# A change to a kernel

A Trainium2 kernel in raw Bass. Each change is traced through the code before it is run; then its result is given, and at the end why.

## The inputs

From the reference program:

~~~python
D_MODEL = 1024
BATCH = 1
SEQ = 256
DEPTH = 2
GRID_W = 64
CTX_LEN = 256
HEAD_DIM = 64
MIX_WIDTH = D_MODEL
FOURIER_GROUPS = 4
FOURIER_WIDTH = MIX_WIDTH // 4
FOURIER_GROUP_DIM = FOURIER_WIDTH // FOURIER_GROUPS
GQA_HEADS = (MIX_WIDTH // 2) // HEAD_DIM
GQA_KV_HEADS = GQA_HEADS // 4
NA_HEADS = (MIX_WIDTH // 4) // HEAD_DIM
NA_WIN_H = 8
NA_WIN_W = 16
Q_BLOCK = 128
ROPE_THETA = 10000.0
ROPE_PAIRS_PER_AXIS = HEAD_DIM // 4
D_FF = 256 * math.ceil(8 * D_MODEL / 3 / 256)
N_BRANCHES = 3
N_MOD = 9
EPS = 1e-6
GQA_Q_WIDTH = GQA_HEADS * HEAD_DIM
GQA_KV_WIDTH = GQA_KV_HEADS * HEAD_DIM
NA_WIDTH = NA_HEADS * HEAD_DIM
PROJ_SPLITS = tuple(int(v) for v in np.cumsum([FOURIER_WIDTH, GQA_Q_WIDTH, GQA_KV_WIDTH, GQA_KV_WIDTH, NA_WIDTH, NA_WIDTH, NA_WIDTH]))
IN_PROJ_WIDTH = PROJ_SPLITS[-1] + N_BRANCHES * D_MODEL
kernel_name = "hybrid_gated_mixer_dit_block"
_drawn_inputs = setup_inputs
def setup_inputs(seed: int = 0) -> dict:
    key = jax.random.key(seed)
    ks = jax.random.split(key, 24)
    f32 = jnp.float32
    L, D = DEPTH, D_MODEL
    def w(k, shape, fan_in, gain=1.0):
        return (gain * fan_in ** -0.5) * jax.random.normal(k, shape, f32)
    def g(k, shape):
        return 1.0 + 0.02 * jax.random.normal(k, shape, f32)
    return {
        "x": jax.random.normal(ks[0], (BATCH, SEQ, D), f32),
        "c": jax.random.normal(ks[1], (BATCH, D), f32),
        "ctx": jax.random.normal(ks[2], (BATCH, CTX_LEN, D), f32),
        "c_ctx": jax.random.normal(ks[3], (D,), f32),
        "mod_w": w(ks[4], (L, D, N_MOD * D), D, 0.5),
        "mod_b": 0.01 * jax.random.normal(ks[5], (L, N_MOD * D), f32),
        "norm_ffn1": g(ks[6], (L, D)),
        "ffn1_w_in": w(ks[7], (L, D, 2 * D_FF), D),
        "ffn1_w_out": w(ks[8], (L, D_FF, D), D_FF),
        "norm_mix": g(ks[9], (L, D)),
        "w_in": w(ks[10], (L, D, IN_PROJ_WIDTH), D),
        "q_norm": g(ks[11], (L, HEAD_DIM)),
        "k_norm": g(ks[12], (L, HEAD_DIM)),
        "na_rpb": 0.1 * jax.random.normal(ks[13], (L, NA_HEADS, 2 * NA_WIN_H - 1, 2 * NA_WIN_W - 1), f32),
        "w_fourier": w(ks[14], (L, FOURIER_WIDTH, D), FOURIER_WIDTH),
        "w_gqa_out": w(ks[15], (L, GQA_Q_WIDTH, D), GQA_Q_WIDTH),
        "w_na_out": w(ks[16], (L, NA_WIDTH, D), NA_WIDTH),
        "w_o": w(ks[17], (L, D, D), D),
        "norm_ffn2": g(ks[18], (L, D)),
        "ffn2_w_in": w(ks[19], (L, D, 2 * D_FF), D),
        "ffn2_w_out": w(ks[20], (L, D_FF, D), D_FF),
        "final_norm": g(ks[21], (D,)),
    }
def setup_inputs(seed=0):
    import zlib
    import numpy as np
    out = dict(_drawn_inputs(seed))
    spreads = {}
    factors = {'mod_b': 5.071,
     'norm_ffn1': 8.0,
     'norm_mix': 8.0,
     'q_norm': 8.0,
     'k_norm': 8.0,
     'na_rpb': 8.0,
     'norm_ffn2': 8.0,
     'final_norm': 2.756}
    for name, (base, spread) in spreads.items():
        noise = np.random.default_rng([zlib.crc32(name.encode()), seed]).standard_normal(out[name].shape)
        drawn = base * np.exp(spread * noise) if base else spread * noise
        out[name] = __import__('jax').numpy.asarray(drawn.astype(out[name].dtype))
    for name, factor in factors.items():
        out[name] = (out[name] * factor).astype(out[name].dtype)
    return out
~~~

## The kernel

This version passes the check below. Parts that the changes do not touch are left out, as marked.

~~~python
from contextlib import ExitStack
import numpy as np
import concourse.bass as bass
from concourse import mybir
F32 = mybir.dt.float32
F32R = mybir.dt.float32r
ALU = mybir.AluOpType
ACT = mybir.ActivationFunctionType
AX_X = mybir.AxisListType.X
P = 128
D = 1024
DC = D // P
SEQ = 256
CTX = 256
TOK = SEQ + CTX
TT = SEQ // P
DEPTH = 2
GRID_W = 64
ROWS = SEQ // GRID_W
HD = 64
KV_HEADS = 2
GQA_CHUNKS = 4
NA_HEADS = 4
# ... lines 24 to 31 left out
COL_F, COL_Q, COL_K, COL_V = 0, 256, 768, 896
COL_NQ, COL_NK, COL_NV, COL_GATE = 1024, 1280, 1536, 1792
MG = 512
MK = 4
MGC = MG // P
# ... lines 37 to 42 stand in the diff
        self.nu, self.steps, self.kd = len(kd), steps, kd
        self.w = w or [1] * len(kd)
        self.g0 = plan["g"]
        self.base = list(plan["loaded"])
        for q in range(steps * self.nu):
            plan["loaded"][(self.g0 + q) % RING] += 16 * self.w[q % self.nu]
        plan["g"] += steps * self.nu
    def at(self, j, c, i=0, per=0):
        q = self.nu * c + j
        slot = (self.g0 + q) % RING
        if self.steps == 1:
            same = [self.w[jj] for jj in range(j + 1) if (j - jj) % RING == 0]
            return slot, self.g0 + q, self.base[slot] + 16 * sum(same)
        turns = self.nu * per // RING
        return slot, self.g0 + q + self.nu * per * i, self.base[slot] + 16 * self.w[j] * (q // RING + 1 + turns * i)
def build(nc, t, out):
    ctx = ExitStack()
    sem = {}
    def S(name):
        if name not in sem:
            sem[name] = ctx.enter_context(nc.semaphore(name))
        return sem[name]
    def place(st, name, shape, dt=F32):
        return st.enter_context(nc.sbuf_tensor(name, shape, dt))
    def sb(name, shape, dt=F32):
        return place(ctx, name, shape, dt)
# ... lines 69 to 71 left out
    QK = [0, 1, 4, 5, 6]
# ... lines 73 to 114 left out
    def jobs(l):
        streams = (0,) if l == DEPTH - 1 else (0, 1)
        return ([("g", c, up, s) for c in range(GQA_CHUNKS) for s in streams for up in (0, 1)]
                + [("n", c, up, s) for c in range(2) for s in streams for up in (0, 1)])
    def between(l):
        nk0, nk1, nq0, nq1, nv0, nv1 = (("head", FILL0 + i) for i in range(6))
        g0, g1, g2 = (("gate", j) for j in range(3))
        if l == DEPTH - 1:
            return [([nk0], [nk1]), ([nq0], [nq1]), ([nv0], [("vt", 1)]), ([nv1], [("vt", 2)]), ([g0], []), ([g1], []), ([g2], [])]
        return [([nk0], [nk1]), ([], []), ([nq0], []), ([], []), ([nq1], []), ([], []),
                ([nv0], [("vt", 1)]), ([nv1], [("vt", 2)]), ([g0], []), ([], []), ([g1], []), ([], []), ([g2], [])]
    def fillers(l):
        return [u for a, b in between(l) for u in a + b if u[0] in ("head", "gate")]
    job0, z0 = [0], [0]
# ... lines 129 to 141 stand in the diff
    sq = sb("sq", [P, 2, TOK])
    ssq = sb("ssq", [P, TOK])
    root = sb("root", [P, TOK])
    rstd = sb("rstd", [P, TOK])
    tmp = sb("tmp", [P, 4, TOK])
    mod_part = sb("mod_part", [P, MG])
    ident = sb("ident", [P, P])
    ones_mean = sb("ones_mean", [P, P])
    ones_f = sb("ones_f", [P, P])
    ones_r = sb("ones_r", [P, P], F32R)
    rope_swap = sb("rope_swap", [P, P])
    vec = sb("vec", [P, DEPTH, V_ROWS])
    sil = sb("sil", [P, DC, 32])
    modcol = sb("modcol", [P, DEPTH, 2, MODC])
    colA = sb("colA", [P, 6, 2, DC])
    colB = sb("colB", [P, 6, 2, DC])
    colG = sb("colG", [P, 6, 2, DC])
    eps_col = sb("eps_col", [P, 1])
    shift_sum = sb("shift_sum", [P, 2, 2])
    gq = sb("gq", [P, DEPTH])
    smax = sb("smax", [P, 2, 2])
    rsum = sb("rsum", [P, 2, 2])
    rstd_col = sb("rstd_col", [P, 2 * TT])
    row_sq = sb("row_sq", [P, 2 * TT])
    rrec = sb("rrec", [P, 2, 2])
    sb("pad", [P, 136])
    with ExitStack() as st:
        h_hi = place(st, "h_hi", [P, FH, TOK], F32R)
        h_lo = place(st, "h_lo", [P, FH, TOK], F32R)
        sg = place(st, "sg", [P, 2, TOK])
        hf = place(st, "hf", [P, 2, TOK])
        mod_w = place(st, "mod_w", [P, 2, WIDE])
# ... lines 174 to 179 stand in the diff
        cat_hi = place(st, "cat_hi", [P, DC, TOK], F32R)
        cat_lo = place(st, "cat_lo", [P, DC, TOK], F32R)
        with ExitStack() as st2:
            qk = place(st2, "qk", [P, 1 + GQA_CHUNKS, TOK])
            nqk = place(st2, "nqk", [P, 4, TOK])
            Vn = place(st2, "Vn", [P, 4, 3 * P])
            bias = place(st2, "bias", [P, TT, NA_HEADS, SEQ])
            with ExitStack() as st3:
                probs = place(st3, "probs", [P, 2, 2, TOK])
                pT = place(st3, "pT", [P, 2, 4, SEQ])
            with ExitStack() as st3:
                fT = place(st3, "fT", [P, 2, TOK])
                Zs = place(st3, "Zs", [P, 2, 4, 2 * P])
                dft_chan = place(st3, "dft_chan", [P, 2 * P])
                dft_tok = place(st3, "dft_tok", [P, 2, TT, SEQ])
# ... lines 195 to 206 left out
    bank = ctx.enter_context(nc.psum_tensor("bank", [P, 8, 512], F32))
# ... lines 208 to 214 left out
    def wait(eng, s, value):
        if not (isinstance(value, int) and value <= 0):
            eng.wait_ge(s, value)
# ... lines 218 to 233 left out
    def finished(ph, j, c, i=0, per=0):
        return ph.at(j, c, i, per)[1] + 1
    def ffn_step(l, f, half):
        return ((2 * l + f - 1) * 2 + half) * FH
    def out_step(l, f, half=0):
        return DC + l * 5 * DC + {1: half * DC, 0: 2 * DC, 2: (3 + half) * DC}[f]
    def x_count(k):
        l, w = divmod(k - 1, 3)
# ... lines 242 to 244 left out
    def phase_of(k):
        l, w = divmod(k, 3)
        return phases[((l, 1, "in", 0), (l, "head"), (l, 2, "in", 0))[w]]
    def bodies_of_mods(l, f, part, half):
        parts = BG_PARTS.get((l, f), {})
        if (part, half) not in parts:
            return None
        names = list(parts)
        first = BG_BASE[l, f] + sum(parts[o] for o in names[:names.index((part, half))])
        lead = 1 if part == "in" and half == 0 and norm_of(l, f) else 0
# ... lines 255 to 262 stand in the diff
        sp.dma_start(ident[:], t["c_ident"]).then_inc(ident_loaded, 16)
        sp.dma_start(vec_rows[:], t["vec_rows"]).then_inc(vec_loaded, 16)
        for s in range(2):
            rows = (t["x"], t["ctx"])[s]
            sp.dma_start(tok_rows[:, TT * s:TT * s + TT, :], rows.rearrange("(a p) d -> p a d", p=P)).then_inc(rows_loaded[s], 16)
        def load(ph, srcs, j, c, i=0, per=0):
            slot, g, _ = ph.at(j, c, i, per)
            wait(sp, S("w_lo_ready"), (g - RING + 1) * 2)
            for p0, p1, k0, k1, src in srcs:
                sp.dma_start(w_raw[p0:p1, slot, k0:k1, :], src).then_inc(w_loaded[slot], 16)
# ... lines 273 to 285 left out
        for key in order:
# ... lines 287 to 309 left out
            elif key[1] == "head":
                w = t["w_in"][l].rearrange("(k p) c -> p k c", p=P)
                for idx, (kind, col) in enumerate(HEAD):
                    if kind == "q":
                        srcs = [(0, P, 0, DC, w[:, :, COL_Q + HD * h:COL_Q + HD * h + HD]) for h in (col, col + GQA_CHUNKS)]
                        slot, g, _ = ph.at(idx, 0)
                        wait(sp, S("w_lo_ready"), (g - RING + 1) * 2)
                        for up in (0, 1):
                            sp.dma_start(w_raw[:, slot, :, HD * up:HD * up + HD], srcs[up][4]).then_inc(w_loaded[slot], 16)
                    else:
                        load(ph, [(0, P, 0, DC, w[:, :, col:col + P])], idx, 0)
            elif key[1] == "gate":
# ... lines 322 to 325 left out
                def body(i):
                    for j in range(3):
                        load(ph, [(0, P, 0, DC, w[:, :, bass.ds(COL_GATE + j * D + i * P, P)])], j, 0, i, 1)
                    cols = bass.ds(i * P, P)
# ... lines 330 to 345 left out
    def _(pool):
        for dst, name in ((head_mean, "c_head_mean"), (rope_swap, "c_rope_swap"), (band, "c_band")):
            pool.dma_start(dst[:], t[name]).then_inc(const_loaded, 16)
        pool.memset(ones_mean[:], 1.0 / D).then_inc(S("ones_set"), 1)
# ... lines 350 to 352 left out
        def lo(ph, j, c, i=0, per=0):
            slot, g, _ = ph.at(j, c, i, per)
            n = ph.kd[j]
            pool.wait_ge(S("w_hi_ready"), g + 1)
            for k0, k1 in ((0, LO_SPLIT), (LO_SPLIT, n)):
                pool.tensor_tensor(w_lo[:, slot, k0:k1, :], w_raw[:, slot, k0:k1, :], w_hi[:, slot, k0:k1, :].bitcast(F32),
                                   ALU.subtract).then_inc(S("w_lo_ready"), 1)
# ... lines 360 to 380 left out
    def _(act):
        def hi(ph, j, c, i=0, per=0):
            slot, g, loaded = ph.at(j, c, i, per)
            n = ph.kd[j]
            act.wait_ge(w_loaded[slot], loaded)
            wait(act, S("w_used"), g - RING + 1)
            act.activation(w_hi[:, slot, 0:n, :], w_raw[:, slot, 0:n, :], ACT.Copy).then_inc(S("w_hi_ready"), 1)
        def first_hi(key):
            ph = phases[key]
            for q in range(2):
                hi(ph, q % ph.nu, q // ph.nu)
# ... lines 392 to 394 left out
        def square_at(M, Q, par, m, n):
            act.wait_ge(S("x_done"), M + 1)
            wait(act, S("ssq_added"), Q - 1)
            act.activation(sq[:, par, 0:n], x[:, bass.ds(m, 1), 0:n].rearrange("p a n -> p (a n)"), ACT.Square).then_inc(S("sq_ready"), 1)
        def first_scaled(k, m, i=0):
# ... lines 400 to 406 stand in the diff
        def root_of(k):
            n = norm_tokens(k) // P
            act.wait_ge(S("ms_ready"), k)
            act.activation(root[:, 0:n], bank[:, 4, 0:n], ACT.Sqrt, bias=eps_col[:, 0:1]).then_inc(S("root_ready"), 1)
        def norm(k, key=None):
            n = norm_tokens(k)
            if k:
                ph = phases[key]
                root_of(k)
                for q in (2, 3):
                    hi(ph, q % ph.nu, q // ph.nu)
            for d in range(DC):
                if k == 0 and d == DC // 2:
                    for G in range(2, N_START):
# ... lines 421 to 440 stand in the diff
            for par in range(2):
                for at, l, col, n in wide_parts(s):
                    w = t["mod_w"][l].rearrange("(k p) c -> p k c", p=P)
                    act.dma_start(mod_w[:, par, at:at + n], w[:, 2 * b + par, col:col + n]).then_inc(mod_loaded[par], 16)
        def copy_mod(G):
            act.wait_ge(S("mod_mm"), 2 * G + 2)
            wait(act, S("mod_turned"), G)
            act.activation(mod_part[:], bank[:, 6, :], ACT.Copy).then_inc(S("mod_copied"), 1)
        def ffn(l, f):
# ... lines 450 to 458 left out
            for half in (0, 1):
# ... lines 460 to 462 left out
                s0 = ffn_step(l, f, half)
                def silu(s, c, i=0):
                    act.wait_ge(S("w_used"), finished(phases[l, f, "in", half], 1, c, i, 2))
                    b = (s0 + c) % 2
                    wait(act, S("h_prod"), s0 + s - 1)
                    act.activation(sg[:, b, 0:n], bank[:, 2 * b + 1, 0:n], ACT.Silu).then_inc(S("silu_ready"), 1)
                def first_silu():
                    act.wait_ge(S("gate_scaled"), 2 * l + f - 1)
                    for v in range(n // SEQ):
                        cols = slice(SEQ * v, SEQ * v + SEQ)
# ... lines 473 to 510 left out
                bodies(act, DC // 2 - 1, body, mods, peel=half == 1 and nxt == 1)
                body(DC // 2 - 1, tail=True)
        act.wait_ge(S("vec_ready"), 1)
        act.wait_ge(S("sil_cleared"), 1)
        act.activation(sil[:, :, 0:2].rearrange("p k v -> p v k"), vec[:, 0, V_C:V_C + 2 * DC].rearrange("p (v k) -> p v k", v=2),
# ... lines 516 to 522 stand in the diff
        act.activation(root[:, 0:2 * TT], row_sq[:], ACT.Sqrt, bias=eps_col[:, 0:1], scale=1.0 / D).then_inc(S("root_ready"), 1)
        first_hi(order[0])
        for G in range(2):
            copy_mod(G)
# ... lines 527 to 539 stand in the diff
                act.activation(head_sq(c, n), qk[:, c, 0:n], ACT.Square).then_inc(S("qk_sq"), 1)
            def root_head(c):
                n = head_tokens(l, HEAD[QK[c]][0])
                act.wait_ge(S("qk_ms"), 5 * l + c + 1)
                wait(act, S("qk_normed"), 5 * l + c)
                act.activation(root[:, 0:n], bank[:, 4, 0:n], ACT.Sqrt, bias=eps_col[:, 0:1]).then_inc(S("qk_root"), 1)
            def copy_head(idx, dst, at):
                n = head_tokens(l, HEAD[idx][0])
                act.wait_ge(S("w_used"), finished(ph, idx, 0))
                return act.activation(dst[:, 0:n], bank[:, at, 0:n], ACT.Copy, scale=HD ** -0.5 if HEAD[idx][0] == "nq" else 1.0)
            def hi_ahead(idx):
                if idx < len(HEAD):
                    hi(ph, idx, 0)
# ... lines 553 to 580 left out
            def exps(q):
                kind, c, up, s = js[q]
                J = job0[l] + q
                keys = TOK if s == 0 else CTX
                act.wait_ge(S("max_ready"), J + 1)
                wait(act, S("pt_ready"), J - 1)
                for b in range(TT):
                    last = act.activation(probs[:, J % 2, b, 0:keys], bank[:, 2 * (J % 2) + b, 0:keys], ACT.Exp,
                                          bias=smax[:, J % 2, b:b + 1], accum_out=rsum[:, J % 2, b:b + 1])
                last.then_inc(S("exp_done"), 1)
            def copy_pt(q):
                J = job0[l] + q
                kind, c, up, s = js[q]
                act.wait_ge(S("pt_ready"), J + 1)
                wait(act, S("o_ready"), J // 2)
                src = bank[:, 5, :].rearrange("p (k t) -> p k t", k=2)
                dst = pT[:, J % 2, 2:4, :] if s == 0 else pT[:, J % 2, 1:2, :]
                act.activation(dst, src if s == 0 else src[:, 0:1, :], ACT.Copy).then_inc(S("pt_act"), 1)
            def evict(u):
# ... lines 600 to 604 left out
                elif kind == "gate":
                    n = late_tokens(l)
                    act.wait_ge(S("qk_normed"), 5 * (l + 1))
                    act.wait_ge(S("w_used"), finished(phases[l, "gate"], at, 0, 0, 1))
                    act.activation(first_sig(at, n), bank[:, 7, 0:n], ACT.Copy).then_inc(S("fill_copied"), 1)
# ... lines 610 to 625 left out
            def gate(i, j):
                act.wait_ge(S("w_used"), finished(ph, j, 0, i, 1))
                wait(act, S("prod_done"), DC * l + i)
# ... lines 629 to 662 left out
        act.activation(root[:, 0:TT], bank[:, 4, 0:TT], ACT.Sqrt, bias=eps_col[:, 0:1]).then_inc(S("root_ready"), 1)
        act.wait_ge(S("row_rstd"), 1)
        for a in range(TT):
            act.wait_ge(S("yt_first"), a + 1)
            act.activation(y_rows[:, a, 0:512], bank[:, 2 * a, :], ACT.Copy, scale=rstd[:, a:a + 1]).then_inc(S("y_rows_act"), 1)
    @block.vector
    def _(dve):
        chain = [0]
        def link(ins):
            chain[0] += 1
            ins.then_inc(S("dve_chain"), 1)
            dve.wait_ge(S("dve_chain"), chain[0])
        def columns_norm(k, d0=0, d1=DC):
# ... lines 676 to 678 left out
            both = lambda cols: cols.unsqueeze(1).to_broadcast([P, 2, d1 - d0])
            gain = vec[:, l, V_N1 + DC * w + d0:V_N1 + DC * w + d1]
            dve.tensor_tensor(colB[:, k, :, d0:d1], modcol[:, l, :, b0:b1], both(vec[:, l, b0:b1]), ALU.add)
            link(dve.tensor_tensor(colA[:, k, :, d0:d1], modcol[:, l, :, a0:a1], both(vec[:, l, a0:a1]), ALU.add))
            link(dve.scalar_tensor_tensor(out=colA[:, k, :, d0:d1], in0=colA[:, k, :, d0:d1], scalar=1.0, in1=both(gain),
# ... lines 684 to 691 stand in the diff
            for v in range(2):
                o = 3 * DC * w + 2 * DC
                link(dve.tensor_tensor(colG[:, k, v, :], modcol[:, l, v, o:o + DC], vec[:, l, o:o + DC], ALU.add))
                if w != 1:
                    link(dve.tensor_scalar(colG[:, k, v, :], colG[:, k, v, :], 0.5, None, ALU.mult))
        def add_squares(Q, par, n):
            dve.wait_ge(S("sq_ready"), Q + 1)
            wait(dve, S("ssq_added"), Q)
            dve.tensor_tensor(ssq[:, 0:n], ssq[:, 0:n], sq[:, par, 0:n], ALU.add).then_inc(S("ssq_added"), 1)
# ... lines 701 to 707 stand in the diff
        def rstd_of(k):
            n = norm_tokens(k)
            tiles = n // P
            dve.wait_ge(S("root_ready"), k + 1)
            link(dve.reciprocal(rstd_col[:, 0:tiles], root[:, 0:tiles]))
            dve.tensor_tensor(rstd[:, 0:n].rearrange("p (a t) -> p a t", t=P), ident[:].unsqueeze(1).to_broadcast([P, tiles, P]),
                              rstd_col[:, 0:tiles].unsqueeze(2).to_broadcast([P, tiles, P]), ALU.mult).then_inc(S("rstd_diag"), 1)
            dve.wait_ge(S("rstd_spread"), k + 1)
        def norm(k):
# ... lines 717 to 719 left out
            def scale(d):
                if d >= 3:
                    dve.wait_ge(S("u_ready"), DC * k + d - 2)
                for v in range(n // SEQ):
                    cols = slice(SEQ * v, SEQ * v + SEQ)
                    last = dve.scalar_tensor_tensor(out=tmp[:, d % 3, cols], in0=x[:, d, cols], scalar=colA[:, k, v, d:d + 1],
                                                    in1=bank[:, 5, cols], op0=ALU.mult, op1=ALU.mult)
                last.then_inc(S("t_ready"), 1)
            scale(0)
            for d in range(DC):
                q = DC * k + d
                halfway = k == 0 and d == DC // 2 - 1
                if d + 1 < DC and not halfway:
                    scale(d + 1)
# ... lines 734 to 751 stand in the diff
            dve.tensor_reduce(modcol[:, layer, :, bass.ds(group * MGC, MGC)], parts, AX_X, ALU.add).then_inc(S("mod_kept"), 1)
        def wide_extract(mods, i):
            if not (mods and i in mods and wide_of(mods[i])[1] == DC // 2 - 1):
                return
            G = mods[i]
            dve.wait_ge(S("mod_mm"), 2 * G + 2)
            link(dve.transpose(mod_part[:], bank[:, 6, :]))
            rows = mod_part[:].rearrange("p (a r) -> p r a", r=32)[:, 0:2]
            parts = wide_parts(wide_of(G)[0])
            for at, l, col, n in parts:
                last = dve.tensor_copy(modcol[:, l, :, col // P:(col + n) // P], rows[:, :, at // P:(at + n) // P])
                if at + n < WIDE:
                    link(last)
            last.then_inc(S("mod_kept"), 1)
        def update(done, b, m, k, n):
            dve.wait_ge(S("w_used"), done)
            for v in range(n // SEQ):
                cols = slice(SEQ * v, SEQ * v + SEQ)
                xs = x[:, bass.ds(m, 1), cols].rearrange("p a n -> p (a n)")
# ... lines 771 to 773 left out
        def ffn(l, f):
# ... lines 775 to 777 left out
            for half in (0, 1):
                s0 = ffn_step(l, f, half)
                mods = bodies_of_mods(l, f, "in", half)
                def hidden(s, c):
                    b = (s0 + c) % 2
                    dve.wait_ge(S("silu_ready"), s0 + s + 1)
                    dve.tensor_tensor(hf[:, b, 0:n], bank[:, 2 * b, 0:n], sg[:, b, 0:n], ALU.mult).then_inc(S("h_prod"), 1)
                    split_hidden(s, b)
                def split_hidden(s, b):
                    dve.wait_ge(S("h_prod"), s0 + s + 1)
                    hs = h_hi[:, bass.ds(s, 1), 0:n].rearrange("p a n -> p (a n)")
                    dve.tensor_copy(hs, hf[:, b, 0:n]).then_inc(S("h_hi_done"), 1)
                    dve.wait_ge(S("h_hi_done"), s0 + s + 1)
                    dve.tensor_tensor(h_lo[:, bass.ds(s, 1), 0:n].rearrange("p a n -> p (a n)"), hf[:, b, 0:n],
                                      hs.bitcast(F32), ALU.subtract).then_inc(S("h_ready"), 1)
# ... lines 793 to 800 stand in the diff
                        last = dve.scalar_tensor_tensor(out=hf[:, b, cols], in0=hf[:, b, cols], scalar=shift_sum[:, 0, v:v + 1],
                                                        in1=sg[:, b, cols], op0=ALU.add, op1=ALU.mult)
                    last.then_inc(S("h_prod"), 1)
                    split_hidden(0, b)
                def body(i):
                    start = half == 0 and isinstance(i, int) and i == 0
# ... lines 807 to 814 left out
                if half == 0:
                    dve.wait_ge(S("mod_kept"), wide_done(l, (3 if f == 1 else 9) * D))
                    columns_gate(k)
                else:
                    if k < 5:
                        dve.wait_ge(S("mod_kept"), wide_done(nxt // 3, (nxt % 3 * 3 + 2) * D))
# ... lines 821 to 824 left out
                def body(i):
                    for c in range(2):
                        update(finished(phases[l, f, "out", half], 1, c, i, 2), 4 + c, c + i * 2, k, n)
                        if half == 1:
# ... lines 829 to 831 left out
                            else:
                                m = c + i * 2
                                dve.wait_ge(S("x_done"), m0 + m + 1)
                                dve.tensor_scalar(y_cols(bass.ds(m, 1)), x[:, bass.ds(m, 1), 0:SEQ].rearrange("p a n -> p (a n)"),
                                                  vec[:, 0, bass.ds(V_FIN + m, 1)], None, ALU.mult).then_inc(S("y_ready_t"), 1)
# ... lines 837 to 843 left out
        dve.tensor_copy(vec[:], bank[:, 6, 0:DEPTH * V_ROWS].rearrange("p (l r) -> p l r", l=DEPTH)).then_inc(S("vec_ready"), 1)
# ... lines 845 to 857 left out
        for l in range(DEPTH):
            ffn(l, 1)
            k = norm_of(l, 0)
            norm(k)
            def raw(c):
                idx = QK[c]
# ... lines 864 to 870 stand in the diff
                    last.then_inc(S("qk_raw"), 1)
                else:
                    dve.tensor_copy(qk[:, c, 0:n], bank[:, idx % 4, 0:n]).then_inc(S("qk_raw"), 1)
            def head_norm(c):
# ... lines 875 to 877 left out
                link(dve.reciprocal(rstd[:, 0:n], root[:, 0:n]))
                dve.scalar_tensor_tensor(out=qk[:, c, 0:n], in0=qk[:, c, 0:n], scalar=gain, in1=rstd[:, 0:n],
                                         op0=ALU.mult, op1=ALU.mult).then_inc(S("qk_normed"), 1)
            def rope(c):
# ... lines 882 to 885 left out
                dve.tensor_tensor(qk[:, c, 0:SEQ], ssq[:, SEQ:TOK], ssq[:, 0:SEQ], ALU.add).then_inc(S("qk_ready"), 1)
# ... lines 887 to 898 left out
            def to_cat(src, c):
                link(dve.tensor_copy(cat_hi[:, c, 0:n], src))
                dve.tensor_tensor(cat_lo[:, c, 0:n], src, cat_hi[:, c, 0:n].bitcast(F32), ALU.subtract).then_inc(S("cat_ready"), 1)
            js = jobs(l)
            per = 2 if l == DEPTH - 1 else 4
            def maximum(q):
                kind, c, up, s = js[q]
                J = job0[l] + q
# ... lines 907 to 913 left out
                dve.tensor_scalar(smax[:, J % 2, :], smax[:, J % 2, :], -1.0, None, ALU.mult).then_inc(S("max_ready"), 1)
# ... lines 915 to 934 left out
            def normalise(q):
                kind, c, up, s = js[q]
                J = job0[l] + q
# ... lines 938 to 944 left out
            def copy_pt(q):
                kind, c, up, s = js[q]
                J = job0[l] + q
                dve.wait_ge(S("pt_ready"), J + 1)
                wait(dve, S("o_ready"), J // 2)
                src = bank[:, 4, :].rearrange("p (k t) -> p k t", k=2)
                dst = pT[:, J % 2, 0:2, :] if s == 0 else pT[:, J % 2, 0:1, :]
                dve.tensor_copy(dst, src if s == 0 else src[:, 0:1, :]).then_inc(S("pt_dve"), 1)
            def finish(p):
                if (2 * p + 2) % per == 0:
                    dve.wait_ge(S("o_ready"), job0[l] // 2 + p + 1)
# ... lines 956 to 976 left out
            def body(i):
                dve.wait_ge(S("sig_ready"), 3 * MG0 + 3 + i * 3)
                dve.wait_ge(S("w_used"), finished(phases[key], 3, 0, i, 1))
# ... lines 980 to 984 left out
                dve.tensor_tensor(tmp[:, 3, 0:n], tmp[:, 0, 0:n], tmp[:, 1, 0:n], ALU.add).then_inc(S("sum_step"), 1)
                dve.wait_ge(S("sum_step"), 2 * MG0 + 1 + i * 2)
                dve.tensor_tensor(tmp[:, 3, 0:n], tmp[:, 3, 0:n], tmp[:, 2, 0:n], ALU.add).then_inc(S("sum_step"), 1)
                dve.wait_ge(S("sum_step"), 2 * MG0 + 2 + i * 2)
                ms = mg_hi[:, bass.ds(i, 1), 0:n].rearrange("p a n -> p (a n)")
                dve.tensor_copy(ms, tmp[:, 3, 0:n]).then_inc(S("mg_hi_done"), 1)
                dve.wait_ge(S("mg_hi_done"), MG0 + 1 + i)
                dve.tensor_tensor(mg_lo[:, bass.ds(i, 1), 0:n].rearrange("p a n -> p (a n)"), tmp[:, 3, 0:n],
                                  ms.bitcast(F32), ALU.subtract).then_inc(S("mg_ready"), 1)
# ... lines 994 to 1006 left out
        dve.wait_ge(S("root_ready"), 3 * DEPTH + 1)
        dve.reciprocal(rstd[:, 0:TT], root[:, 0:TT]).then_inc(S("row_rstd"), 1)
        dve.wait_ge(S("row_rstd"), 1)
        for a in range(TT):
            dve.wait_ge(S("yt_last"), a + 1)
            dve.tensor_scalar(y_rows[:, a, 512:D], bank[:, 2 * a + 1, :], rstd[:, a:a + 1], None, ALU.mult).then_inc(S("y_rows_dve"), 1)
    @block.tensor
    def _(pe):
        def products(ph, j, c, i, per, dst, hi_, lo_, k0, n, start, stop, k_wait=None):
            slot, g, _ = ph.at(j, c, i, per)
            nk = ph.kd[j]
            for kk in range(nk):
                if kk in (0, LO_SPLIT):
                    pe.wait_ge(S("w_lo_ready"), g * 2 + (2 if kk else 1))
                if k_wait:
                    k_wait(k0 + kk)
# ... lines 1023 to 1031 stand in the diff
            for (j, c) in units:
                slot, g, _ = ph.at(j, c)
                slots.append(slot)
                goals.append(g * 2)
            if early:
                pe.wait_ge(S("shift_ready"), k)
            for kk in range(DC):
                if kk in (0, LO_SPLIT):
                    pe.wait_ge(S("w_lo_ready"), max(goals) + (2 if kk else 1))
                if early:
# ... lines 1042 to 1065 stand in the diff
            def half_pair(c, kk0, between=()):
                slots = []
                for j in range(2):
                    slot, g, _ = ph.at(j, c)
                    pe.wait_ge(S("w_lo_ready"), g * 2 + (2 if kk0 else 1))
                    slots.append(slot)
                for kk in range(kk0, kk0 + DC // 2):
                    pe.wait_ge(S("u_ready"), kk + 1)
                    for j, s in enumerate(slots):
                        last = three(bank[:, 2 * c + j, 0:n], s, kk, u_hi, u_lo, kk, n, kk == 0, kk == DC - 1)
                        if kk == DC - 1:
                            last.then_inc(S("w_used"), 1)
                    for step in between[kk - kk0:kk - kk0 + 1]:
# ... lines 1079 to 1094 left out
        def spread(k):
            n = norm_tokens(k)
            pe.wait_ge(S("rstd_diag"), k + 1)
            pe.matmul(bank[:, 5, 0:n], ones_f[:], rstd[:, 0:n], start=True, stop=True).then_inc(S("rstd_spread"), 1)
        def mod_rounds(G):
            wait(pe, S("mod_copied"), G)
# ... lines 1101 to 1118 left out
        def mod_turn(G):
            pe.wait_ge(S("mod_copied"), G + 1)
            wait(pe, S("mod_kept"), G)
# ... lines 1122 to 1124 left out
        def ffn(l, f):
            k = norm_of(l, f)
            n = norm_tokens(k)
            for half in (0, 1):
                ph = phases[l, f, "in", half]
                s0 = ffn_step(l, f, half)
# ... lines 1131 to 1139 stand in the diff
                def body(i):
                    if half == 0 and not k and isinstance(i, int) and i == 0:
                        start_pairs(n)
                        return
                    for c in range(2):
# ... lines 1145 to 1152 left out
                def body(i):
                    for c in range(2):
                        pe.wait_ge(S("x_done"), m0 - 1 + c + i * 2)
                        for j in range(2):
                            def hidden_wait(kc):
                                if kc == 0:
                                    pe.wait_ge(S("h_ready"), s0 + FH - 2)
                                elif kc >= FH - 2:
                                    pe.wait_ge(S("h_ready"), s0 + kc + 1)
# ... lines 1162 to 1174 left out
        def turn_x(d):
            wait(pe, S("x_done"), d - 2)
# ... lines 1177 to 1192 left out
        for l in range(DEPTH):
# ... lines 1194 to 1199 left out
            def statistics(c):
                n = head_tokens(l, HEAD[QK[c]][0])
                pe.wait_ge(S("qk_sq"), 5 * l + c + 1)
                wait(pe, S("qk_root"), 5 * l + c)
                pe.matmul(bank[:, 4, 0:n], head_mean[:], head_sq(c, n), start=True, stop=True).then_inc(S("qk_ms"), 1)
            def swap(c):
                pe.wait_ge(S("qk_normed"), 5 * l + c + 1)
                wait(pe, S("qk_ready"), 5 * l + c)
                pe.matmul(bank[:, 5, 0:SEQ], rope_swap[:], qk[:, c, 0:SEQ], start=True, stop=True).then_inc(S("qk_swapped"), 1)
# ... lines 1209 to 1212 left out
            def channels(c):
                if c == 0:
                    pe.wait_ge(S("dft_loaded"), 32 * (l + 1))
                    pe.wait_ge(S("qk_raw"), 5 * l + 2)
                pe.wait_ge(S("head_copied"), 3 * l + c + 1)
                for b in range(tiles // 2):
                    if c == 1:
                        pe.wait_ge(S("z_copied"), z0[l] + b + 1)
                    for a in range(2):
                        o = (2 * b + a) * P
                        last = pe.matmul(bank[:, 6 + b, 2 * P * a:2 * P * a + 2 * P], fT[:, c, o:o + P], dft_chan[:],
                                         start=True, stop=True)
                    last.then_inc(S("z_ready"), 1)
            def positions(c):
                pe.wait_ge(S("z_copied"), z0[l] + tiles)
                for s in range(tiles // TT):
                    for a in range(TT):
                        for part in range(2):
                            last = pe.matmul(bank[:, 6 + c, SEQ * s:SEQ * s + SEQ], Zs[:, c, TT * s + a, P * part:P * part + P],
                                             dft_tok[:, part, a, :], start=a == 0 and part == 0, stop=a == TT - 1 and part == 1)
                last.then_inc(S("four_ready"), 1)
# ... lines 1234 to 1240 stand in the diff
            channels(0)
            statistics(1)
            swap(0)
            pe.wait_ge(S("qk_raw"), 5 * l + 2)
# ... lines 1245 to 1260 left out
            def scores(p):
# ... lines 1262 to 1268 left out
                if p:
                    pe.wait_ge(S("exp_done"), job0[l] + 2 * p)
# ... lines 1271 to 1307 left out
            def transposes(q):
                kind, c, up, s = js[q]
                J = job0[l] + q
                pe.wait_ge(S("p_ready"), J + 1)
                wait(pe, S("pt_act"), J)
                wait(pe, S("pt_dve"), J)
                for kt in range(4 if s == 0 else 2):
                    for b in range(TT):
                        dst = bank[:, 4 + kt // 2, SEQ * (kt % 2) + P * b:SEQ * (kt % 2) + P * b + P] if s == 0 \
# ... lines 1317 to 1319 left out
            def values(p):
# ... lines 1321 to 1325 left out
                pe.wait_ge(S("pt_act"), job0[l] + 2 * p + 2)
                pe.wait_ge(S("pt_dve"), job0[l] + 2 * p + 2)
                tiles_ = 4 if s == 0 else 2
                for kt in range(tiles_):
                    key_tile = kt if s == 0 else 2 + kt
                    for up in (0, 1):
                        v0 = HD * up if kind == "g" else P + P * c + HD * up
                        dst = bank[HD * up:HD * up + HD, 6, SEQ * s:SEQ * s + SEQ]
                        last = pe.matmul(dst, Vn[:, key_tile, v0:v0 + HD], pT[:, up, kt, :], start=kt == 0, stop=kt == tiles_ - 1)
                last.then_inc(S("o_ready"), 1)
# ... lines 1336 to 1359 left out
            pe.wait_ge(S("exp_done"), job0[l] + N)
            pe.wait_ge(S("pt_dve"), job0[l] + N)
            pe.wait_ge(S("pt_act"), job0[l] + N)
            MG0 = DC * l
            def body(i):
                for j in range(3):
                    if isinstance(i, int) and i == 0:
                        continue
                    wait(pe, S("sig_ready"), 3 * MG0 + j - 2 + i * 3)
                    products(ph, j, 0, i, 1, bank[:, j, 0:n], u_hi, u_lo, 0, n, True, True)
                wait(pe, S("prod_done"), MG0 + i)
                if isinstance(i, int):
                    pe.wait_ge(S("cat_ready"), DC * (l + 1))
                slot, g, _ = ph.at(3, 0, i, 1)
# ... lines 1374 to 1377 left out
                last.then_inc(S("w_used"), 1)
# ... lines 1379 to 1405 left out
        pe.wait_ge(S("ssq_added"), DC * 3 * DEPTH)
# ... lines 1407 to 1412 left out
def constants():
# ... lines 1414 to 1424 left out
    pair = (np.arange(P) % HD) // 2
# ... lines 1426 to 1431 left out
    both = np.stack([np.cos(b) * norm, -np.sin(b) * norm])
# ... lines 1433 to 1469 left out
~~~

## The check

Each version is built for the chip and then run in the instruction-level simulator with its race detector on. The run must end, and the outputs must be finite and agree with the reference within bounds. A version can fail by a data race, a semaphore race, a deadlock, NaN or inf, wrong values, a read of memory that it has not written, or a refusal by the build. The simulator fills memory that was never written with NaN and refuses most reads of bytes that still belong to an earlier tile. The race detector takes semaphore waits and drains, with what follows from them, as order. Queue order serves between TensorE's matmuls and transposes, except in the row-tile case below; on another engine it does not order a compute instruction's write after an earlier compute instruction's read, whatever the distance. It also counts as data races, when nothing orders them, two engines on one PSUM bank and 32-partition quadrant, reads included; two matmuls from different row tiles of one tiling mode into one bank and quadrant; and two Pool instructions in which different Q7 cores both read or both write the same 16 partitions, the cores being counted from each operand's start partition. A wait on an engine's compute instruction covers its earlier compute instructions. Most reads of SBUF or PSUM bytes last written under another tensor's name are refused, padding included.

## Change 1, to the kernel above

~~~diff
--- before.py
+++ after.py
@@ -37,6 +37,7 @@
 N_START = 4
 RING = 4
 LO_SPLIT = 4
+U_GAP = 16
 V_MODB, V_N1, V_NM, V_N2, V_FIN, V_C, V_CC, V_QN, V_KN, V_ROWS = 0, 72, 80, 88, 96, 104, 112, 120, 121, 122
 class Phase:
     def __init__(self, plan, steps, kd, w=None):
@@ -129,13 +130,12 @@
     for l in range(DEPTH):
         job0.append(job0[-1] + len(jobs(l)))
         z0.append(z0[-1] + (TT if l == DEPTH - 1 else 2 * TT))
-    vec_rows = sb("vec_rows", [V_ROWS, DEPTH, P])
     band = sb("band", [P, GRID_W])
     head_mean = sb("head_mean", [P, P])
-    shift_split = sb("shift_split", [P, DC, 4], F32R)
+    sb("pad_x", [P, 32])
     x = sb("x", [P, DC, TOK])
-    u_hi = sb("u_hi", [P, DC, TOK], F32R)
-    u_lo = sb("u_lo", [P, DC, TOK], F32R)
+    u_hi = sb("u_hi", [P, DC, 2, SEQ + U_GAP], F32R)
+    u_lo = sb("u_lo", [P, DC, 2, SEQ + U_GAP], F32R)
     w_raw = sb("w_raw", [P, RING, 8, P])
     w_hi = sb("w_hi", [P, RING, 8, P], F32R)
     w_lo = sb("w_lo", [P, RING, 8, P], F32R)
@@ -174,6 +174,7 @@
     with ExitStack() as st:
         tok_rows = place(st, "tok_rows", [P, 2 * TT, D])
         mod_first = place(st, "mod_first", [P, N_START, DC, MG])
+        vec_rows = place(st, "vec_rows", [V_ROWS, DEPTH, P])
     with ExitStack() as st:
         y_rows = place(st, "y_rows", [P, TT, D])
     with ExitStack() as st:
@@ -255,8 +256,13 @@
         return {lead + q: first + q for q in range(parts[part, half])}
     def mods_done(l, f):
         return N_START + sum(BG_COUNT[k] for k in BG_COUNT if k <= (l, f)) // (DC // 2)
-    MEAN_AT = {TOK: 2, SEQ: 4}
-    SPREAD_AT = {TOK: 5, SEQ: None}
+    MEAN_AT = {2 * TOK: 1, TOK + SEQ: 2, 2 * SEQ: 1}
+    SPREAD_AT = {2 * TOK: 3, TOK + SEQ: 4, 2 * SEQ: 4}
+    def first_bank(k):
+        l, w = divmod(k, 3)
+        return 0 if w == 1 else 2 * (ffn_step(l, (1, 0, 2)[w], 0) % 2)
+    def first_half(k, u, v):
+        return bank[:, first_bank(k) + u, 0:SEQ] if v == 0 else bank[:, 6 + u, 0:SEQ]
     block = ctx.enter_context(nc.Block())
     @block.sync
     def _(sp):
@@ -400,7 +406,7 @@
             act.wait_ge(S("x_done"), x_count(k) + m + 1 + i * 2)
             for v in range(norm_tokens(k) // SEQ):
                 cols = slice(SEQ * v, SEQ * v + SEQ)
-                last = act.activation(u_hi[:, bass.ds(m + i * 2, 1), cols].rearrange("p a n -> p (a n)"),
+                last = act.activation(u_hi[:, bass.ds(m + i * 2, 1), v, 0:SEQ].rearrange("p a n -> p (a n)"),
                                       x[:, bass.ds(m + i * 2, 1), cols].rearrange("p a n -> p (a n)"),
                                       ACT.Copy, scale=colA[:, k, v, bass.ds(m + i * 2, 1)])
             last.then_inc(S("first_hi_done"), 1)
@@ -421,20 +427,21 @@
                         hi(phases[order[0]], G - 2, 1)
                         copy_mod(G)
                     load_mod(BG_BASE[0, 1])
-                if k and d in (DC - 3, DC - 1):
-                    q = 4 + (d == DC - 1)
-                    hi(ph, q % ph.nu, q // ph.nu)
                 q = DC * k + d
-                if k:
-                    act.wait_ge(S("first_used"), DC * (k - 1) + d + 1)
+                if k and d < DC - 1:
+                    act.wait_ge(S("first_used"), (DC - 1) * (k - 1) + d + 1)
+                elif k:
+                    act.wait_ge(S("w_used"), finished(ph, 1 % ph.nu, 1 // ph.nu))
                 act.wait_ge(S("t_ready"), q + 1)
                 for v in range(n // SEQ):
                     cols = slice(SEQ * v, SEQ * v + SEQ)
-                    last = act.activation(u_hi[:, d, cols], tmp[:, d % 3, cols], ACT.Identity, bias=colB[:, k, v, d:d + 1])
+                    last = act.activation(u_hi[:, d, v, 0:SEQ], tmp[:, d % 3, cols], ACT.Identity, bias=colB[:, k, v, d:d + 1])
                 last.then_inc(S("u_hi_done"), 1)
-                if k and d == DC - 1:
-                    act.wait_ge(S("rstd_spread"), k + 1)
-                    act.activation(rstd[:, 0:n], bank[:, 5, 0:n], ACT.Copy).then_inc(S("rstd_copied"), 1)
+            if k:
+                act.wait_ge(S("rstd_spread"), k + 1)
+                act.activation(rstd[:, 0:n], bank[:, 5, 0:n], ACT.Copy).then_inc(S("rstd_copied"), 1)
+                for q in (4, 5):
+                    hi(ph, q % ph.nu, q // ph.nu)
         def load_mod(G):
             act.wait_ge(S("mod_mm"), 2 * G)
             s, b = wide_of(G)
@@ -516,7 +523,7 @@
                        ACT.Silu).then_inc(S("sil_ready"), 1)
         for a in range(2 * TT):
             act.wait_ge(rows_loaded[a // TT], 16)
-            act.activation(u_lo[:, 2 * a:2 * a + 2, :].rearrange("p a n -> p (a n)"), tok_rows[:, a, :], ACT.Square,
+            act.activation(u_lo[:, 2 * a:2 * a + 2].rearrange("p a v n -> p (a v n)")[:, 0:D], tok_rows[:, a, :], ACT.Square,
                            accum_out=row_sq[:, a:a + 1]).then_inc(S("row_sq_done"), 1)
         act.wait_ge(S("ones_set"), 3)
         act.wait_ge(S("row_sq_done"), 2 * TT)
@@ -527,13 +534,14 @@
         norm(0)
         for l in range(DEPTH):
             ffn(l, 1)
+            wait(act, S("o_ready"), job0[l] // 2)
+            act.dma_start(dft_chan[:], t["c_dft_chan"]).then_inc(S("dft_loaded"), 16)
+            act.dma_start(dft_tok[:], t["c_dft_tok"]).then_inc(S("dft_loaded"), 16)
             norm(norm_of(l, 0), (l, "head"))
             ph = phases[l, "head"]
             act.wait_ge(S("u_ready"), DC * (norm_of(l, 0) + 1))
             act.dma_start(rope_cs, t["c_rope"]).then_inc(S("rope_loaded"), 16)
             act.dma_start(bias[:], t["na_bias"][l]).then_inc(S("bias_loaded"), 16)
-            act.dma_start(dft_chan[:], t["c_dft_chan"]).then_inc(S("dft_loaded"), 16)
-            act.dma_start(dft_tok[:], t["c_dft_tok"]).then_inc(S("dft_loaded"), 16)
             def square_head(c):
                 n = head_tokens(l, HEAD[QK[c]][0])
                 act.wait_ge(S("qk_raw"), 5 * l + c + 1)
@@ -684,8 +692,8 @@
                                           op0=ALU.add, op1=ALU.mult))
             if k:
                 shift = colB[:, k].rearrange("p v d -> p d v")
-                link(dve.tensor_copy(shift_split[:, :, 0:2], shift))
-                dve.tensor_tensor(shift_split[:, :, 2:4], shift, shift_split[:, :, 0:2].bitcast(F32), ALU.subtract)\
+                link(dve.tensor_copy(u_hi[:, :, 0, SEQ:SEQ + 2], shift))
+                dve.tensor_tensor(u_lo[:, :, 0, SEQ:SEQ + 2], shift, u_hi[:, :, 0, SEQ:SEQ + 2].bitcast(F32), ALU.subtract)\
                    .then_inc(S("shift_ready"), 1)
         def columns_gate(k):
             l, w = k // 3, k % 3
@@ -701,7 +709,8 @@
         def first_split(k, m, i=0):
             dve.wait_ge(S("first_hi_done"), DC * (k - 1) + m + 1 + i * 2)
             for v in range(norm_tokens(k) // SEQ):
-                xs, hs, ls = (a[:, bass.ds(m + i * 2, 1), SEQ * v:SEQ * v + SEQ].rearrange("p a n -> p (a n)") for a in (x, u_hi, u_lo))
+                xs = x[:, bass.ds(m + i * 2, 1), SEQ * v:SEQ * v + SEQ].rearrange("p a n -> p (a n)")
+                hs, ls = (a[:, bass.ds(m + i * 2, 1), v, 0:SEQ].rearrange("p a n -> p (a n)") for a in (u_hi, u_lo))
                 last = dve.scalar_tensor_tensor(out=ls, in0=xs, scalar=colA[:, k, v, bass.ds(m + i * 2, 1)], in1=hs.bitcast(F32),
                                                 op0=ALU.mult, op1=ALU.subtract)
             last.then_inc(S("first_u_ready"), 1)
@@ -734,18 +743,18 @@
                 dve.wait_ge(S("u_hi_done"), q + 1)
                 for v in range(n // SEQ):
                     cols = slice(SEQ * v, SEQ * v + SEQ)
-                    last = dve.scalar_tensor_tensor(out=u_lo[:, d, cols], in0=tmp[:, d % 3, cols], scalar=colB[:, k, v, d:d + 1],
-                                                    in1=u_hi[:, d, cols].bitcast(F32), op0=ALU.add, op1=ALU.subtract)
+                    last = dve.scalar_tensor_tensor(out=u_lo[:, d, v, 0:SEQ], in0=tmp[:, d % 3, cols], scalar=colB[:, k, v, d:d + 1],
+                                                    in1=u_hi[:, d, v, 0:SEQ].bitcast(F32), op0=ALU.add, op1=ALU.subtract)
                 last.then_inc(S("u_ready"), 1)
                 if halfway:
                     start_columns(1)
                     scale(d + 1)
             if k:
                 dve.wait_ge(S("rstd_copied"), k)
-                dve.wait_ge(S("w_used"), finished(phase_of(k), 1, 0))
-                sums = bank[:, 6:8, 0:4].rearrange("p u (a v) -> p u a v", a=2)
-                link(dve.tensor_copy(shift_sum[:], sums[:, :, 0, :]))
-                link(dve.tensor_tensor(shift_sum[:], shift_sum[:], sums[:, :, 1, :], ALU.add))
+                ph = phase_of(k)
+                dve.wait_ge(S("w_used"), finished(ph, 1 % ph.nu, 1 // ph.nu))
+                b = first_bank(k)
+                link(dve.tensor_copy(shift_sum[:], bank[:, b:b + 2, SEQ:SEQ + 2]))
         def mod_extract(G, layer, group):
             dve.wait_ge(S("mod_turned"), G + 1)
             parts = bank[:, 7, :].rearrange("p (a j r) -> p r a j", a=MGC, j=4)[:, 0:2]
@@ -793,8 +802,12 @@
                 def first_hidden():
                     b = s0 % 2
                     dve.wait_ge(S("w_used"), finished(phases[l, f, "in", 0], 1, 0))
-                    dve.tensor_tensor(sg[:, b, 0:n], bank[:, 2 * b + 1, 0:n], rstd[:, 0:n], ALU.mult).then_inc(S("gate_scaled"), 1)
-                    link(dve.tensor_tensor(hf[:, b, 0:n], bank[:, 2 * b, 0:n], rstd[:, 0:n], ALU.mult))
+                    for u, (dst, done) in ((1, (sg, "gate_scaled")), (0, (hf, "up_scaled"))):
+                        for v in range(n // SEQ):
+                            cols = slice(SEQ * v, SEQ * v + SEQ)
+                            last = dve.tensor_tensor(dst[:, b, cols], first_half(k, u, v), rstd[:, cols], ALU.mult)
+                        last.then_inc(S(done), 1)
+                    dve.wait_ge(S("up_scaled"), 2 * l + f - 1)
                     dve.wait_ge(S("silu_ready"), s0 + 1)
                     for v in range(n // SEQ):
                         cols = slice(SEQ * v, SEQ * v + SEQ)
@@ -864,7 +877,10 @@
                 n = head_tokens(l, HEAD[idx][0])
                 dve.wait_ge(S("w_used"), finished(phases[l, "head"], idx, 0))
                 if c < 2:
-                    link(dve.tensor_tensor(qk[:, c, 0:n], bank[:, idx % 4, 0:n], rstd[:, 0:n], ALU.mult))
+                    for v in range(n // SEQ):
+                        cols = slice(SEQ * v, SEQ * v + SEQ)
+                        last = dve.tensor_tensor(qk[:, c, cols], first_half(k, idx, v), rstd[:, cols], ALU.mult)
+                    link(last)
                     for v in range(n // SEQ):
                         cols = slice(SEQ * v, SEQ * v + SEQ)
                         last = dve.tensor_scalar(qk[:, c, cols], qk[:, c, cols], shift_sum[:, idx, v:v + 1], None, ALU.add)
@@ -1023,9 +1039,18 @@
                 last = three(dst, slot, kk, hi_, lo_, k0 + kk, n, start and kk == 0, stop and kk == nk - 1)
             last.then_inc(S("w_used"), 1)
         def three(dst, slot, kk, hi_, lo_, ka, n, start, stop):
-            pe.matmul(dst, w_hi[:, slot, kk, :], hi_[:, ka, 0:n], start=start, stop=False)
-            pe.matmul(dst, w_hi[:, slot, kk, :], lo_[:, ka, 0:n], start=False, stop=False)
-            return pe.matmul(dst, w_lo[:, slot, kk, :], hi_[:, ka, 0:n], start=False, stop=stop)
+            if hi_ is u_hi and n == TOK:
+                dst = dst.rearrange("p (v n) -> p v n", v=2)
+                hi_, lo_ = u_hi[:, ka, :, 0:SEQ], u_lo[:, ka, :, 0:SEQ]
+            elif hi_ is u_hi:
+                hi_, lo_ = u_hi[:, ka, 0, 0:n], u_lo[:, ka, 0, 0:n]
+            else:
+                hi_, lo_ = hi_[:, ka, 0:n], lo_[:, ka, 0:n]
+            return three_of(dst, slot, kk, hi_, lo_, start, stop)
+        def three_of(dst, slot, kk, hi_, lo_, start, stop):
+            pe.matmul(dst, w_hi[:, slot, kk, :], hi_, start=start, stop=False)
+            pe.matmul(dst, w_hi[:, slot, kk, :], lo_, start=False, stop=False)
+            return pe.matmul(dst, w_lo[:, slot, kk, :], hi_, start=False, stop=stop)
         def pair(ph, units, dsts, n, k, first=True):
             early = first and k > 0
             slots, goals = [], []
@@ -1042,24 +1067,22 @@
                     pe.wait_ge(S("first_u_ready"), DC * (k - 1) + kk + 1)
                 else:
                     pe.wait_ge(S("u_ready"), DC * k + kk + 1)
-                for s, d, nn in zip(slots, dsts, n):
-                    last = three(d, s, kk, u_hi, u_lo, kk, nn, kk == 0, kk == DC - 1)
-                    if kk == DC - 1 and not early:
+                for u, (s, d, nn) in enumerate(zip(slots, dsts, n)):
+                    ends = kk == 0, kk == DC - 1
+                    if not early:
+                        last = three(bank[:, d, 0:nn], s, kk, u_hi, u_lo, kk, nn, *ends)
+                    else:
+                        last = three_of(bank[:, d, 0:SEQ + 2], s, kk, u_hi[:, kk, 0, 0:SEQ + 2], u_lo[:, kk, 0, 0:SEQ + 2], *ends)
+                        if nn == TOK:
+                            last = three_of(bank[:, 6 + u, 0:SEQ], s, kk, u_hi[:, kk, 1, 0:SEQ], u_lo[:, kk, 1, 0:SEQ], *ends)
+                    if kk == DC - 1:
                         last.then_inc(S("w_used"), 1)
                 if early:
-                    last.then_inc(S("first_used"), 1)
-                    if kk == MEAN_AT[n[0]]:
+                    if kk < DC - 1:
+                        last.then_inc(S("first_used"), 1)
+                    if kk == MEAN_AT[sum(n)]:
                         mean_square(k)
-                    if kk == SPREAD_AT[n[0]]:
-                        spread(k)
-            if early:
-                for u, s in enumerate(slots):
-                    shift = bank[:, 6 + u, 0:4]
-                    for kk in range(DC):
-                        pe.matmul(shift, w_hi[:, s, kk, :], shift_split[:, kk, :], start=kk == 0, stop=False)
-                        last = pe.matmul(shift, w_lo[:, s, kk, :], shift_split[:, kk, :], start=False, stop=kk == DC - 1)
-                    last.then_inc(S("w_used"), 1)
-                    if u == 0 and SPREAD_AT[n[0]] is None:
+                    if kk == SPREAD_AT[sum(n)]:
                         spread(k)
         def start_pairs(n):
             ph = phases[order[0]]
@@ -1131,9 +1154,13 @@
                 mods = bodies_of_mods(l, f, "in", half)
                 def hidden(s, c, i):
                     b = (s0 + c) % 2
-                    wait(pe, S("h_prod"), s0 + s - 1)
+                    if k and half == 0 and isinstance(s, int) and s == 2:
+                        pe.wait_ge(S("gate_scaled"), 2 * l + f - 1)
+                        pe.wait_ge(S("up_scaled"), 2 * l + f - 1)
+                    else:
+                        wait(pe, S("h_prod"), s0 + s - 1)
                     if isinstance(s, int) and s < 2 and half == 0:
-                        pair(ph, [(0, s), (1, s)], [bank[:, 2 * b, 0:n], bank[:, 2 * b + 1, 0:n]], [n, n], k, s == 0)
+                        pair(ph, [(0, s), (1, s)], [2 * b, 2 * b + 1], [n, n], k, s == 0)
                         return
                     for j in range(2):
                         products(ph, j, c, i, 2, bank[:, 2 * b + j, 0:n], u_hi, u_lo, 0, n, True, True)
@@ -1234,7 +1261,7 @@
             for idx in (0, 2):
                 n = head_tokens(l, HEAD[idx][0])
                 n1 = head_tokens(l, HEAD[idx + 1][0])
-                pair(ph, [(idx, 0), (idx + 1, 0)], [bank[:, idx, 0:n], bank[:, idx + 1, 0:n1]], [n, n1], k, idx == 0)
+                pair(ph, [(idx, 0), (idx + 1, 0)], [idx, idx + 1], [n, n1], k, idx == 0)
             statistics(0)
             pe.wait_ge(S("qk_raw"), 5 * l + 1)
             unit(4, 0)
~~~

### Trace

1. Hunks in order.
- `U_GAP = 16`, a new constant.
- `vec_rows` and `shift_split` leave the permanent area, `pad_x` enters, and `u_hi`/`u_lo` become `[P, DC, 2, 272]`. `vec_rows` joins the `tok_rows`/`mod_first` overlay.
- `MEAN_AT`/`SPREAD_AT` are rekeyed. `first_bank` and `first_half` are new (banks 0, 1, 6, 7).
- ACT: first scaling and norm use the `v` index. `first_used` covers 7 steps and `w_used` the eighth; the rstd copy and `hi` 4, 5 follow the loop. Row squares take the flat `u_lo`. The dft loads move before `norm`.
- DVE: shifts go into the gap, `shift_sum` is a single copy, `first_hidden` and `raw` read `first_half`, and `up_scaled` is new.
- PE: `three` and `three_of`; the early pair writes 258 columns plus banks 6, 7; `hidden` has a new wait at s == 2; the head passes bank numbers.

2. Space. The st overlay is 16384 + 65536 + 1024 = 82944. The fourier one is 32768 (cat) + 10240 + 8192 + 6144 + 8192 = 65536, plus fT 4096, Zs 8192, dft_chan 1024, dft_tok 4096 = 82944. The maximum among printed overlays does not grow. Permanent: 896 (band, head_mean, pad_x) + 16384 (x) + 34816 (u) + 49152 (w) + 4096 (sq) + 6144 (ssq, root, rstd) + 8192 (tmp) + 2048 (mod_part) + 2560 (ident, ones, rope_swap) + 976 (vec) + 1024 (sil) + 1152 (modcol, taking MODC as 72) + 1152 (colA, colB, colG) + 108 (small ones) + 544 (pad) = 129244. Together 212188, against about 212,800. That leaves about 600 bytes, and rounding a dozen small tensors up to 32 bytes costs under 300. Overlays in the left-out lines cannot be summed.

3. Does `vec_rows` lose its bytes early? It lies at overlay bytes 81920..82944, over the end of `dft_tok`. ACT passes `vec_ready`, posted after PE has turned `vec_rows` into bank 6, before it issues the dft DMAs. The load is under the same name. Ordered.

4. Dft loads before `norm`. Their bytes are 77824..82944. FH is 11, so h_hi, h_lo, sg and hf end at 53248. `mod_part` holds 16 blocks of 32 per partition, and `rows[:, :, at // P...]` indexes them, so WIDE is at most 2048 and `mod_w` ends by 69632. In layer 1 the bytes cover layer 0's pT (73728..81920). `wait(act, S("o_ready"), job0[l] // 2)` is 24 // 2 = 12, one per `values(p)` of 12, so every pT read is over. For l = 0 the older occupants are `mod_first` and `vec_rows`; `copy_mod(3)` waited for `mod_mm` 8. PE waits `dft_loaded` at 32*(l+1). Sound on what is printed.

5. Gap contents. Early matmuls read `[kk, 0, 0:258]`. Columns 0:256 come from `first_scaled` and `first_split`, while 256:258 come from `columns_norm(k)`. The copy into `u_hi` is linked before the subtraction, and the latter posts `shift_ready`, which PE awaits. All eight d are written with two v each. Nothing reads v = 1's gap. Row squares cover 1024 of 1088 flat elements, and the shift columns are rewritten before k = 1. Does norm's rewrite of `u_hi[:, d, v, 0:SEQ]` touch the gap? No.

6. Arithmetic. The shift gets w_hi·hi + w_hi·lo + w_lo·hi, at the accuracy of the main product. Output columns 256:258 of banks b, b+1 hold v = 0, 1, so `shift_sum[P,2,2]` matches `bank[:, b:b+2, SEQ:SEQ+2]`. `ffn_step(l, f, 0)` is a multiple of 22, so `first_bank` is 0, and the pair passes `2 * b` = 0. The DVE operands take one PSUM input each. 258 fp32 fit one bank.

7. Keys. Ffn with both streams gives 1024, a last-layer ffn2 gives 512, and the head gives 1024 or, with key tokens full and query tokens SEQ, 768. Each has an entry. The definition of `head_tokens` is left out.

8. Progress at k = 1. PE kk = 0, 1, then `mean_square` needs all squares, which depend on the finished out phase. ACT takes the root, then `hi` 2, 3 with goals g0-1, g0. DVE forms the diagonal, and PE spreads after kk = 3 or 4. ACT then needs `first_used` (DC-1)*(k-1)+d+1: 1..7 for k = 1, 8..14 for k = 2, matching seven increments each. At d = 7 it needs `w_used` g0+2, posted at kk = 7 by the two units. Those depend only on `first_u_ready` and `w_lo_ready` of slots already prepared. After the loop come `rstd_copied`, then `hi` 4, 5 needing g0+1, g0+2. The second pair uses q = 2, 3, ready earlier. No cycle.

9. Bank 5. ACT's copy now follows `t_ready` for d = 7, so DVE's scaling reads are over. The DVE work after it reads banks 0, 1. The next PE write to bank 5 follows `rstd_copied` through `qk_normed` or `h_ready`.

10. Reuse of banks 0, 1, 6, 7 afterwards. In ffn, s = 2 returns to banks 0, 1. PE waits `gate_scaled` and `up_scaled` at 2l+f-1 where s is the Python int 2; 2l+f-1 is 1, 2, 3 for the three non-initial ffn phases. A wait on DVE covers its earlier `shift_sum` read. Both v halves precede each increment, so banks 6 and 7 are free too. Modulation bodies start at `lead` = 1, the body of s = 2. Where the mod rounds stand inside that body is left out. With a dynamic s, `h_prod` at s0+1 is stronger. In the head, `unit(4, 0)` waits `qk_raw` 5l+1, and `channels(0)`, writing bank 6, waits 5l+2, after both raws.

11. Start of banks 6, 7. Earlier they were written only after kk = 7; now at kk = 0, behind `shift_ready` k and `first_u_ready` 8(k-1)+1. DVE's `wide_extract` reads bank 6. Could one in the final out half still be running? `columns_norm(nxt)` follows `mod_kept` for the needed shift columns, but a round placed in (out, 1) would come later. The last PE out body waits `x_done` only to m0+6. A wide extraction sited after body 2 would not be covered by that wait. `BG_PARTS` and the DVE body order are left out, so no failure is shown. Attention's bank 6 reads are covered by `cat_ready`, and the gate filler in bank 7 by its copies ahead of the out phase.

12. `first_hidden`: `hf` is reread after the `up_scaled` wait, and `sg` after `silu_ready`. ACT's in-place silu waits `gate_scaled`. Closed.

13. Weighing. Counts, layout, values and progress hold. The riskiest new access is PE's kk = 0 write to banks 6 and 7. Its later readers are closed by the two scaled waits and by `qk_raw` 5l+2; its earlier ones rest on `shift_ready` and unseen mod placement. The forecast is a pass, with a data race on bank 6 as the main alternative.

Verdict before the run: it passes the check (chance of passing: 75 in 100).

### Result

The version passed the check. It also gave the right result on a Trainium2 chip.

## Why change 1 passed

A near version failed with a data race:

~~~text
PsumBankConflict: PSUM bank conflict (core 0): Activation READ(bank) and the earlier DVE READ(bank) both use PSUM bank 5, partitions 0-31, and nothing orders them: the earlier instruction is DVE instruction #203 and engine Activation is only synchronized with DVE instructions through #199.
[cut]
~~~

From that version to this one:

~~~diff
--- before.py
+++ after.py
@@ -429,7 +429,4 @@
                     load_mod(BG_BASE[0, 1])
                 q = DC * k + d
-                if k and d == 0:
-                    act.wait_ge(S("rstd_spread"), k + 1)
-                    act.activation(rstd[:, 0:n], bank[:, 5, 0:n], ACT.Copy).then_inc(S("rstd_copied"), 1)
                 if k and d < DC - 1:
                     act.wait_ge(S("first_used"), (DC - 1) * (k - 1) + d + 1)
@@ -441,6 +438,9 @@
                     last = act.activation(u_hi[:, d, v, 0:SEQ], tmp[:, d % 3, cols], ACT.Identity, bias=colB[:, k, v, d:d + 1])
                 last.then_inc(S("u_hi_done"), 1)
-            for q in (4, 5) if k else ():
-                hi(ph, q % ph.nu, q // ph.nu)
+            if k:
+                act.wait_ge(S("rstd_spread"), k + 1)
+                act.activation(rstd[:, 0:n], bank[:, 5, 0:n], ACT.Copy).then_inc(S("rstd_copied"), 1)
+                for q in (4, 5):
+                    hi(ph, q % ph.nu, q // ph.nu)
         def load_mod(G):
             act.wait_ge(S("mod_mm"), 2 * G)
~~~

The delicate place is ACT's read of bank 5, `act.activation(rstd[:, 0:n], bank[:, 5, 0:n], ACT.Copy)`. DVE reads the same bank in `scale(d)` through `in1=bank[:, 5, cols]`, and the check counts two engines on one bank and quadrant as a race, reads included. The PSUM page says the same of the chip: ScalarE-read with VectorE-read raises the collision.

In this version the copy stands after the loop over d. By then ACT has passed `act.wait_ge(S("t_ready"), q + 1)` with d = 7, and `t_ready` is posted by the last instruction of `scale(7)`, so every DVE read of bank 5 for that k is finished. What DVE still does in the loop after `scale(7)` is to write `u_lo` from `tmp` and `u_hi`, which are in SBUF. Then come `dve.wait_ge(S("rstd_copied"), k)`, the wait on `w_used` and the read of banks 0 and 1.

The near version put the copy at `if k and d == 0:`, behind `rstd_spread` alone, which the spread matmul posts. That same increment releases DVE's `scale(0)`, so nothing ordered the two readers. The message names an Activation read and an earlier DVE read of bank 5, with Activation synchronized only through DVE #199 and the reader at #203. That #203 is one of the `scale` reads is likely; the message prints only the ids.

The trace in hindsight. Step 9 decided it: "DVE's scaling reads are over" once `t_ready` for d = 7 has been awaited, which is the order the near version lacked. Step 13 named a different access, banks 6 and 7, as the riskiest. Recounted: 7 increments of `first_used` per norm give 1..7 and 8..14; 24 // 2 = 12; the layout sum is 129244 + 82944 = 212188, about 600 under about 212,800. The pass settles for the simulator the doubt in step 11, an extraction from bank 6 running into PE's kk = 0 write, and the unseen overlays in step 2. Steps 2, 7, 10 and 11 rested in part on left-out lines (`head_tokens`, `BG_PARTS`, the DVE body order), and step 4 took FH and WIDE without printed definitions.

To carry over. When a PSUM read is moved to another place in its engine's stream, check that a wait already passed covers the other engine's reads of that bank too, not just the matmul that filled it.
